# A change to a kernel

A Trainium2 kernel in Tile. Each change is traced through the code before it is run; then its result is given, and at the end why.

## The inputs

From the reference program:

~~~python
D_MODEL = 1024
BATCH = 1
SEQ = 512
DEPTH = 1
GRID_W = 64
CTX_LEN = 256
MIX_WIDTH = D_MODEL
FOURIER_HEAD_DIM = 64
FOURIER_WIDTH = MIX_WIDTH // 4
FOURIER_HEADS = FOURIER_WIDTH // FOURIER_HEAD_DIM
SSD_WIDTH = MIX_WIDTH - FOURIER_WIDTH
SSD_HEAD_DIM = 64
SSD_HEADS = SSD_WIDTH // SSD_HEAD_DIM
SSD_GROUPS = 4
SSD_STATE = 128
GROUP_STATE = SSD_GROUPS * SSD_STATE
CONV_WIDTH = 3
CHUNK = 128
D_FF = 2816
N_MOD = 9
MACARON_WEIGHT = 0.5
EPS = 1e-6
CONV_DIM = GROUP_STATE + SSD_WIDTH + GROUP_STATE
PROJ_WIDTH = FOURIER_WIDTH + SSD_WIDTH + CONV_DIM + 2 * SSD_HEADS
DEPTH_2 = 2
HEAD_DIM = 64
BLOCK = 128
ROPE_THETA = 10000.0
FOX_HEADS = 8
DSA_HEADS = 8
IDX_HEADS = 4
IDX_DIM = 64
DSA_TOPK_MAX = 256
RET_HEADS = 8
SWA_Q_HEADS = 8
SWA_KV_HEADS = 2
SWA_WINDOW = 128
N_BRANCH = 4
BRANCH_WIDTH = 8 * HEAD_DIM
N_IN = sum(COL_SIZES)
_drawn_inputs = setup_inputs
def setup_inputs(seed=0):
    out = dict(first_inputs(seed))
    for name, value in second_inputs(seed + 1).items():
        if name != "x":
            out[name + "_2"] = value
    return out
def setup_inputs(seed=0):
    import zlib
    import numpy as np
    out = dict(_drawn_inputs(seed))
    spreads = {}
    factors = {'conv_b': 2.938,
     'd_skip': 3.075,
     'forget_bias_2': 40.416,
     'ret_norm_2': 6.945,
     'attn_sinks_2': 97.107,
     'ffn_norm_2': 3.054,
     'conv_b_2': 5.849,
     'final_norm_2': 21.71}
    for name, (base, spread) in spreads.items():
        noise = np.random.default_rng([zlib.crc32(name.encode()), seed]).standard_normal(out[name].shape)
        drawn = base * np.exp(spread * noise) if base else spread * noise
        out[name] = jnp.asarray(drawn.astype(out[name].dtype))
    for name, factor in factors.items():
        out[name] = (out[name] * factor).astype(out[name].dtype)
    return out
~~~

## The kernel

This version passes the check below. Parts that the changes do not touch are left out, as marked.

~~~python
from contextlib import ExitStack
import numpy as np
import concourse.bass as bass
import concourse.tile as tile
from concourse import mybir
F32 = mybir.dt.float32
F32R = mybir.dt.float32r
BF16 = mybir.dt.bfloat16
I32 = mybir.dt.int32
AF = mybir.ActivationFunctionType
ALU = mybir.AluOpType
AX = mybir.AxisListType
PSUM = bass.MemoryType.PSUM
D = 1024
T = 512
TC = 256
KT = D // 128
FF = 2816
NF = FF // 128
EPS = 1e-6
# ... lines 21 to 31 stand in the diff
        self.ptags = {a: b.split() for a, b in (x.split(":") for x in spec.split("/"))}
    def ps(self, kind):
        tags = self.ptags[kind]
# ... lines 35 to 49 stand in the diff
            s = slice(a, a + step)
            nc.scalar.copy(hi[:, s], raw[:, s])
            nc.vector.tensor_tensor(lo[:, s], raw[:, s], hi.bitcast(F32)[:, s], op=ALU.subtract)
        return hi, lo
    def mm_fm(self, out, parts, cols):
        nc = self.nc
        ops = []
        for (hi, lo), ldw, c0, m, h in parts:
            for k, (hh, hl) in enumerate(h):
                a = hi[:, k * ldw + c0:k * ldw + c0 + m]
                ops += [(a, hh), (a, hl)]
        for (hi, lo), ldw, c0, m, h in parts:
            ops += [(lo[:, k * ldw + c0:k * ldw + c0 + m], hh) for k, (hh, hl) in enumerate(h)]
        for i, (a, b) in enumerate(ops):
            nc.tensor.matmul(out, a, b[:, cols], start=(i == 0), stop=(i == len(ops) - 1))
    def split(self, hi, lo, src):
        self.nc.scalar.copy(hi, src)
        self.nc.vector.tensor_tensor(lo, src, hi.bitcast(F32), op=ALU.subtract)
    def rsqrt(self, pool, v, shape, q):
        nc = self.nc
        t = pool.tile(shape, I32, name="rq" + q, tag="rq" + q, bufs=2)
        y = pool.tile(shape, F32, name="ry" + q, tag="ry" + q, bufs=2)
        w = pool.tile(shape, F32, name="rw" + q, tag="rw" + q, bufs=2)
        nc.vector.tensor_scalar(t, v.bitcast(I32), 1, None, op0=ALU.logical_shift_right)
        nc.vector.tensor_scalar(y.bitcast(I32), t, -1, 0x5F3759DF, op0=ALU.mult, op1=ALU.add)
        for _ in range(3):
            nc.vector.tensor_tensor(w, y, y, op=ALU.mult)
# ... lines 77 to 92 stand in the diff
        for j in range(n // 128):
# ... lines 94 to 104 stand in the diff
            if shift is None:
                nc.scalar.copy(hh[:, cols], t)
                nc.vector.tensor_tensor(hl[:, cols], t, hh.bitcast(F32)[:, cols], op=ALU.subtract)
            else:
                b = shift[:, k:k + 1]
# ... lines 110 to 123 stand in the diff
        self.wp = es.enter_context(tc.tile_pool(name="wp", bufs=1))
        self.tmp = es.enter_context(tc.tile_pool(name="tmp", bufs=2))
        self.psum = es.enter_context(tc.tile_pool(name="psum", bufs=2, space=PSUM))
        self.pturn = {}
        self.banks("x:px s pt/m:y")
        c = self.const
# ... lines 130 to 140 stand in the diff
                for k in range(KT)]
    def v(self, name):
        a, n = VEC[name]
        return self.vec[:, a:a + n]
    def ada_setup(self):
        nc, c = self.nc, self.const
        cc = c.tile([128, KT, 2], F32, name="cc")
        nc.sync.dma_start(cc, self.I["cc"])
        sc = c.tile([128, KT, 2], F32, name="sc")
        nc.scalar.activation(sc, cc, AF.Silu)
        self.c4 = c.tile([128, KT, 4], F32R, name="c4")
        nc.scalar.copy(self.c4[:, :, 0:2], sc)
        nc.vector.tensor_tensor(self.c4[:, :, 2:4], sc, self.c4.bitcast(F32)[:, :, 0:2], op=ALU.subtract)
        self.comb = c.tile([4, 2], F32, name="comb")
        nc.scalar.dma_start(self.comb, self.I["comb"])
        self.mod = c.tile([128, 9, KT, 2], F32, name="mod")
    def ada_chunk(self, j):
        nc = self.nc
        m, q = divmod(j, 4)
        t = self.ps("a")
        ps = t[0:4, 0:256]
        for a in range(2):
            w = self.wchunk(self.I["ada_w"][j, a])
            for i in range(2):
# ... lines 165 to 179 stand in the diff
        return t
    def mod_gate(self, m, g, name, w, f):
        t = self.const.tile([128, KT], F32, name=name)
        self.nc.vector.scalar_tensor_tensor(t, self.mod[:, m, :, w], f, g, op0=ALU.mult, op1=ALU.mult)
        return t
    def ffn(self, nm, h, y, n, q, groups, pool, side=(), halves=False):
        nc = self.nc
        side = list(side)
        each = -(-len(side) // (NF - 6))
# ... lines 189 to 195 stand in the diff
            else:
                pg = self.proj(self.wchunk(gu[f, 0]), h, n)
                pu = self.proj(self.wchunk(gu[f, 1]), h, n)
            sl = self.tmp.tile([128, 512], F32, name="sl", tag="sl", bufs=2)[:, :n]
            nc.scalar.activation(sl, pg, AF.Silu)
            nc.vector.tensor_tensor(sl, sl, pu, op=ALU.mult)
            for _ in range(each):
                if side:
                    side.pop(0)()
            return sl
        def take(ct, cols, t, fi):
            if fi == 0:
                nc.scalar.copy(y[ct][:, cols], t)
            else:
                nc.vector.tensor_tensor(y[ct][:, cols], y[ct][:, cols], t, op=ALU.add)
# ... lines 211 to 236 left out
        for cols, then in groups:
# ... lines 238 to 246 left out
        nc.scalar.activation(o, ps, AF.Identity, bias=bias, scale=taps[2] if lag == 2 else taps[1])
# ... lines 248 to 254 left out
    def conv_mix(self, ps, n, t, out):
        taps = [self.v(f"cw{j}")[:, t:t + 1] for j in range(3)]
        acc = self.tmp.tile([128, 512], F32, name="sl", tag="sl", bufs=2)
        self.conv3(ps, n, taps, self.v("cb")[:, t:t + 1], acc, 1)
        self.nc.scalar.activation(out, acc[:, :n], AF.Silu)
    def to_tm(self, src, n, dst, pool=None):
# ... lines 261 to 266 left out
    def softplus(self, dtr, nt, pool, q):
# ... lines 268 to 272 left out
        nc.vector.tensor_tensor(x, dtr, self.dtb.unsqueeze(1).to_broadcast(sh), op=ALU.add)
        u = new("spu")
        nc.vector.scalar_tensor_tensor(u, x, -1.0, x, op0=ALU.mult, op1=ALU.max)
        nc.scalar.activation(u, u, AF.Exp, scale=-1.0)
# ... lines 277 to 279 left out
        nc.vector.tensor_tensor(dt, u, x, op=ALU.add)
        da = new("spa")
        nc.vector.tensor_tensor(da, dt, self.na.unsqueeze(1).to_broadcast(sh), op=ALU.mult)
        return dt, da
    def mix_setup(self):
        nc, c = self.nc, self.const
# ... lines 286 to 296 stand in the diff
                self.mm_fm(t[:, cols], [(w, m, 0, m, h)], cols)
        return out
    def proj(self, w, h, n, m=128):
        t = self.ps("x")[:m, :n]
        self.mm_fm(t, [(w, m, 0, m, h)], slice(0, n))
        return t
    def dt_proj(self, h, n, pool, q):
        nc = self.nc
        p = self.proj(self.wchunk(self.I["w_dt"], KT * 24), h, n, 24)
        d = pool.tile([24, n], F32, name="dtf" + q)
        nc.scalar.copy(d, p)
        r = pool.tile([128, n // 128, 24], F32, name="dtr" + q)
        self.to_tm(d, n, r)
        return self.softplus(r, n // 128, pool, q)
    def ctx_states(self, h, pool, hout):
        nc = self.nc
        dt, da = self.dt_proj(h, TC, pool, "c")
# ... lines 314 to 350 left out
    def fourier(self, h, pool, mixt):
        nc, I = self.nc, self.I
# ... lines 353 to 361 left out
        ws = []
# ... lines 363 to 373 left out
        for p in range(2):
# ... lines 375 to 377 left out
            for c in range(4):
                t = self.ps("m")
                nc.tensor.matmul(t[:, :256], u[:, c * 128:(c + 1) * 128], ws[p], start=True, stop=True)
                nc.vector.tensor_copy(us[:, c, p, :], t[:, :256])
        for p in range(2):
            t = self.ps("m")
            for i in range(8):
                a, c = divmod(i, 4)
# ... lines 386 to 392 stand in the diff
        xs = pool.tile([128, 4, 384], F32, name="xsT", tag="xsT", bufs=2)
        bm = pool.tile([128, 4, 256], F32, name="bmT", tag="bmT", bufs=1)
        for u in range(2):
            p = self.proj(self.wchunk(self.I["w_bm"][2 * pr + u]), h, T)
            f = pool.tile([128, T], F32, name="bmF", tag="bmF", bufs=2)
            self.conv_mix(p, T, 10 + 2 * pr + u, f)
            self.to_tm(f, T, bm[:, :, u * 128:(u + 1) * 128])
            bmF.append(f)
        for u in range(3):
            p = self.proj(self.wchunk(self.I["w_xs"][3 * pr + u]), h, T)
            f = pool.tile([128, T], F32, name="xsF", tag="xsF", bufs=2)
            self.conv_mix(p, T, 4 + 3 * pr + u, f)
            self.to_tm(f, T, xs[:, :, u * 128:(u + 1) * 128])
        for u in range(2):
            p = self.proj(self.wchunk(self.I["w_cm"][2 * pr + u]), h, T)
# ... lines 408 to 413 stand in the diff
        def heads(a):
            return a.rearrange("p (h e) -> p h e", e=64)
        hp = [[None] * 4, [None] * 4]
        for d in range(2):
            order = range(4) if d == 0 else range(3, -1, -1)
            cur = h0[d][pr]
            for i, c in enumerate(order):
                hp[d][c] = cur
# ... lines 422 to 433 left out
        for c in range(4):
# ... lines 435 to 439 left out
            for m in (self.le, self.ge):
# ... lines 441 to 443 left out
                cb.append(a)
            xd = []
            for d in range(2):
                a = pool.tile([128, 6, 64], F32, name="xd", tag="xd", bufs=4)
                nc.gpsimd.tensor_tensor(a, heads(xs[:, c, :]), col(dt[:, c, :], d), op=ALU.mult)
                xd.append(a)
            ms = []
            for g in range(2):
# ... lines 452 to 461 stand in the diff
                mm = []
                for d in range(2):
                    a = pool.tile([128, 3, 128], F32, name="mm", tag="mm", bufs=4)
                    nc.vector.tensor_tensor(a, e, cb[d][:, g, :].unsqueeze(1).to_broadcast([128, 3, 128]), op=ALU.mult)
                    mm.append(a)
                ms.append(mm)
# ... lines 468 to 473 left out
            yc = heads(yt)
# ... lines 475 to 477 left out
            for d in range(2):
                yo = self.ps("m")
                for g in range(2):
                    nc.tensor.matmul(yo[:, g * 192:(g + 1) * 192], cmF[g][:, ch], hp[d][c][:, 3 * g:3 * g + 3, :],
# ... lines 482 to 484 left out
                nc.gpsimd.tensor_tensor(yc, yc, a, op=ALU.add)
            nc.vector.tensor_tensor(y[:, c, :], y[:, c, :], yt, op=ALU.mult)
            for g in range(2):
# ... lines 488 to 543 stand in the diff
        s = slice(c * 128, (c + 1) * 128)
        for k in range(k0, k0 + nk):
            b = hi[:, (k - k0) * cw:(k - k0 + 1) * cw]
            nc.tensor.matmul(out, h[k][0][:, s], b, start=(k == 0), stop=False)
            nc.tensor.matmul(out, h[k][1][:, s], b, start=False, stop=False)
# ... lines 549 to 563 stand in the diff
        nc.vector.tensor_scalar(z, u, 2.0, None, op0=ALU.add)
        nc.vector.reciprocal(z, z)
# ... lines 566 to 568 left out
        for j in (15, 13, 11, 9, 7, 5, 3):
            nc.vector.scalar_tensor_tensor(u, u, 2.0 / j, z2, op0=ALU.add, op1=ALU.mult)
        nc.vector.scalar_tensor_tensor(u, u, 2.0, z, op0=ALU.add, op1=ALU.mult)
    def layer_setup(self, pool):
        nc, I = self.nc, self.I
# ... lines 574 to 602 left out
    def proj_tm(self, l, name, j, h, take):
        ws = [self.wchunk(self.I[f"L_{name}"][l, j, a]) for a in range(2)]
# ... lines 605 to 609 left out
    def softmax_pv(self, s, n, negm, sums, hcol, y, ycol, vs, flip):
        nc, p = self.nc, self.at
        e = p.tile([128, T], F32, name="ae", tag="ae", bufs=2)[:, :n]
        nc.scalar.activation(e, s, AF.Exp, bias=negm, scale=-1.0, accum_out=sums[:, hcol:hcol + 1])
        pt = self.ps("t")
# ... lines 615 to 624 left out
    def y_out(self, yps, rec, nh, qt, j0):
# ... lines 626 to 637 left out
        src = t[:, :nj * 128].rearrange("p (j q) -> p j q", j=nj)
        hh, hl = self.yt
        cols = slice(qt * 128, (qt + 1) * 128)
        nc.scalar.copy(hh[:, j0:j0 + nj, cols], src)
        nc.vector.tensor_tensor(hl[:, j0:j0 + nj, cols], src, hh.bitcast(F32)[:, j0:j0 + nj, cols], op=ALU.subtract)
    def dsa_index(self, l, h):
        nc, p = self.nc, self.at
        srcs = [(self.I["L_kB"][l, 0], SLOT, 128), (self.I["L_vB"][l], KT * 76, 76)]
# ... lines 646 to 655 left out
        for ps in pq:
# ... lines 657 to 722 left out
        nc.scalar.activation(u, u, AF.Exp, scale=-1.0)
# ... lines 724 to 729 left out
        ps = self.ps("m")
# ... lines 731 to 789 left out
        def take(i, ps):
            t = p.tile([128, T], F32, name="aq", tag="aq", bufs=4)
            self.rope(ps, t)
            q.append(t)
        self.proj2(l, "qD", h, take)
        return q, k, v, sk, nsk
    def swa(self, q, k, v, sk, nsk):
        nc = self.nc
        for qt in range(4):
# ... lines 799 to 802 left out
            for i in range(4):
                for b in range(2):
                    hd = i + 4 * b
# ... lines 806 to 818 left out
    def ret_proj(self, l, h):
        nc, p = self.nc, self.at
        q, k = [], []
        for nm, tag, dst in (("qC", "aq", q), ("kC", "ak", k)):
            def take(i, ps, tag=tag, dst=dst):
                t = p.tile([128, T], F32, name=tag, tag=tag, bufs=4)
                self.rope(ps, t)
                dst.append(t)
# ... lines 827 to 838 left out
    def ret(self, l, q, k, v, g):
        nc, p = self.nc, self.at
        rb = [p.tile([128, 4, 128], F32, name="rx", tag="rx", bufs=2) for _ in range(2)]
        for t in rb:
            nc.gpsimd.memset(t, 0.0)
        rn = p.tile([128, 512], F32, name="rr", tag="rr", bufs=2)
        nc.scalar.dma_start(rn, self.I["retn"][l])
        cur = None
        for c in range(4):
            ch = slice(c * 128, (c + 1) * 128)
            y = self.ps("y")
            for b in range(2):
# ... lines 851 to 856 left out
                for u in range(4):
                    hd = 2 * u + b
# ... lines 859 to 872 left out
            if c < 3:
# ... lines 874 to 879 left out
                up = self.ps("s")
# ... lines 881 to 884 left out
                for a in range(2):
                    r = slice(64 * a, 64 * a + 64)
                    src = up.rearrange("p (i e) -> p i e", i=4)[r, :, 64 * a:64 * a + 64]
# ... lines 888 to 899 left out
            sq = p.tile(sh, F32, name="aet", tag="aet", bufs=2)
# ... lines 901 to 912 left out
        for ct in cts:
# ... lines 914 to 917 left out
    def branch(self, l, n, first, cts):
        nc = self.nc
        hh, hl = self.yt
        yt = [(hh[:, j, :], hl[:, j, :]) for j in range(4)]
        for ct in cts:
            if ct % 2 == 0:
                self.wb = self.wchunk(self.I["L_br"][l, n, ct // 2])
            pb = self.ps("x")
            self.mm_fm(pb, [(self.wb, 256, (ct % 2) * 128, 128, yt)], slice(0, T))
            e, m = self.sg[n, ct], self.merged[ct]
            if first:
                nc.vector.scalar_tensor_tensor(m, e, 1.0, pb, op0=ALU.add, op1=ALU.mult)
            else:
                nc.vector.scalar_tensor_tensor(e, e, 1.0, pb, op0=ALU.add, op1=ALU.mult)
# ... lines 932 to 938 stand in the diff
            if a < 4:
                self.gates(l, n, h, range(a + 4, a + 6))
    def attention(self, l, h):
# ... lines 942 to 946 left out
        def take(i, ps):
            t = self.at.tile([128, T], F32, name="aq", tag="aq", bufs=4)
            self.rope(ps, t)
            qB.append(t)
        self.proj2(l, "qB", h, take)
# ... lines 952 to 956 left out
        self.banks("x:px s pt/m:y")
    def ffn2(self, l, h, x, groups, pool):
# ... lines 959 to 965 stand in the diff
                ps = first.pop(0) if first else self.proj(self.wchunk(up[f, u]), h, T)
                ft = f + u * NF
                o = pool.tile([128, T], F32, name=f"cv{u}", tag=f"cv{u}", bufs=2)
                self.conv3(ps, T, [vb[f"w{j}"][:, ft:ft + 1] for j in range(3)], vb["b"][:, ft:ft + 1], o, 2)
                cv.append(o)
            nc.scalar.activation(cv[0], cv[0], AF.Silu)
            nc.vector.tensor_tensor(cv[0], cv[0], cv[1], op=ALU.mult)
            return cv[0]
        def take(ct, cols, t, fi):
            nc.vector.tensor_tensor(x[ct][:, cols], x[ct][:, cols], t, op=ALU.add)
        self.ffn_down(self.I["L_dn"][l], tile_, T, "x", groups, pool, take)
    def tiles(self, pool, n, q):
        return [pool.tile([128, n], F32, name=f"{q}{k}") for k in range(KT)]
    def run(self):
        tc, nc, I = self.tc, self.nc, self.I
        H = (slice(0, 256), slice(256, 512))
# ... lines 982 to 1056 stand in the diff
            gm = self.mod_gate(5, self.v("mxpost"), "gm", 0, 1.0)
            g2 = self.mod_gate(8, self.v("f2post"), "g2", 0, 0.5)
            s2 = self.mod_scale(7, self.v("f2pre"), "s2", 0)
            def after_mix(c):
                def f():
# ... lines 1062 to 1069 stand in the diff
                def after_ffn(c):
                    def f():
                        self.post_norm_add(x, y, c, g2)
                        self.norm_split(x, c, h, self.v("an0"))
                        for k in range(KT):
                            nc.sync.dma_start(lx[0][k][:, c], x[k][:, c])
                    return f
                self.ffn("f2", h, y, T, "x", [(c, after_ffn(c)) for c in H], fp, halves=True)
            rb.close()
            self.layer_setup(es.enter_context(tc.tile_pool(name="lc", bufs=1)))
            for l in range(2):
# ... lines 1081 to 1084 left out
                with tc.tile_pool(name="at", bufs=1) as self.at:
# ... lines 1086 to 1090 left out
                with tc.tile_pool(name="mh", bufs=1) as mh:
# ... lines 1092 to 1100 left out
                def after_layer(c):
                    def f():
                        if l == 0:
                            self.norm_split(x, c, h, self.v("an1"))
                            for k in range(KT):
                                nc.sync.dma_start(lx[1][k][:, c], x[k][:, c])
                        else:
                            self.final(x, c)
                    return f
# ... lines 1110 to 1115 stand in the diff
        g = self.v("final")
        for k in range(KT):
# ... lines 1118 to 1121 left out
    cols, at = [], 0
# ... lines 1123 to 1127 left out
    return np.ascontiguousarray(np.concatenate(cols, axis=1))
# ... lines 1129 to 1144 left out
def mix_consts():
    t = np.arange(128)
    a, b = t[:, None], t[None, :]
    tri = np.stack([a > b, a < b, a <= b, a >= b, a == b], axis=1).astype(np.float32)
# ... lines 1149 to 1159 left out
    return dict(tri=tri, dft_d=dd, dft_c=np.ascontiguousarray(c), dft_s=np.ascontiguousarray(s))
# ... lines 1161 to 1163 left out
def layer_consts():
# ... lines 1165 to 1175 left out
    le = (n[:, None] <= n[None, :]).astype(np.float32)
# ... lines 1177 to 1241 left out
    ins = {k: nc.dram_tensor(k, a.shape, mybir.dt.from_np(a.dtype), kind="ExternalInput").ap()
           for k, a in arrays.items()}
# ... lines 1244 to 1248 left out
~~~

## The check

Each version is built for the chip and then run in the instruction-level simulator with its race detector on. The run must end, and the outputs must be finite and agree with the reference within bounds. A version can fail by a data race, a semaphore race, a deadlock, NaN or inf, wrong values, a read of memory that it has not written, or a refusal by the build. The simulator fills memory that was never written with NaN and refuses most reads of bytes that still belong to an earlier tile. Tile gives a tile its slot at its first write; tiles of one tag take their slots in the order in which the code first writes them, while other ready work may be reordered; a deadlock over slots is found when the kernel is built.

## Change 1, to the kernel above

~~~diff
--- before.py
+++ after.py
@@ -21,11 +21,13 @@
 SLOT = 1024
 FCS = (8, 8, 2, 4)
 RING = 10
-AHEAD = 400
+AHEAD = 480
+AHEADS = (440, 480, 480, 480)
+SUM = 4
 class K:
     def __init__(self, tc, I, O):
         self.tc, self.nc, self.I, self.O = tc, tc.nc, I, O
-        self.keep = {}
+        self.early = None
     def bcast(self, ap, n):
         return ap.to_broadcast([ap.shape[0], n])
     def banks(self, spec):
@@ -35,15 +37,18 @@
         i = self.pturn[kind] = self.pturn.get(kind, 0) + 1
         t = tags[i % len(tags)]
         return self.psum.tile([128, 512], F32, name=t, tag=t, bufs=2)
-    def wchunk(self, src, n=SLOT, parts=1, pool=None):
-        nc = self.nc
-        raw = self.wp.tile([128, SLOT], F32, name="raw", tag="raw", bufs=3)
+    def wchunk(self, src, n=SLOT, parts=1, pool=None, bufs=2):
+        nc = self.nc
+        if self.early is None:
+            raw = self.wp.tile([128, SLOT], F32, name="raw", tag="raw", bufs=3)
+        else:
+            raw = self.early.tile([128, SLOT], F32, name="eraw", tag="eraw", bufs=6)
         if pool is None:
             hi = self.wp.tile([128, SLOT], F32R, name="whi", tag="whi", bufs=4)
             lo = self.wp.tile([128, SLOT], F32R, name="wlo", tag="wlo", bufs=4)
         else:
-            hi = pool.tile([128, SLOT], F32R, name="xhi", tag="xhi", bufs=2)
-            lo = pool.tile([128, SLOT], F32R, name="xlo", tag="xlo", bufs=2)
+            hi = pool.tile([128, SLOT], F32R, name="xhi", tag="xhi", bufs=bufs)
+            lo = pool.tile([128, SLOT], F32R, name="xlo", tag="xlo", bufs=bufs)
         nc.sync.dma_start(raw[:, :n], src)
         step = n // parts
         for a in range(0, n, step):
@@ -77,16 +82,21 @@
             nc.vector.scalar_tensor_tensor(w, w, -0.5, v, op0=ALU.mult, op1=ALU.mult)
             nc.vector.scalar_tensor_tensor(y, w, 1.5, y, op0=ALU.add, op1=ALU.mult)
         return y
-    def rstd(self, tiles, cols):
+    def rstd(self, tiles, cols, run=SUM):
         nc = self.nc
         n = cols.stop - cols.start
         ps = self.ps("m")
+        acc = None
         for i, x in enumerate(tiles):
-            sq = self.tmp.tile([128, 256], F32, name="nsq", tag="nsq", bufs=4)
-            nc.scalar.activation(sq[:, :n], x[:, cols], AF.Square)
-            for j in range(n // 128):
-                nc.tensor.matmul(ps[:, j:j + 1], sq[:, j * 128:(j + 1) * 128], self.ones[:, 0:1],
-                                 start=(i == 0 and j == 0), stop=(i == KT - 1), skip_group_check=True)
+            sq = self.tmp.tile([128, 256], F32, name="nsq", tag="nsq", bufs=4)[:, :n]
+            nc.scalar.activation(sq, x[:, cols], AF.Square)
+            if i % run:
+                nc.vector.tensor_tensor(sq, sq, acc, op=ALU.add)
+            acc = sq
+            if i % run == run - 1:
+                for j in range(n // 128):
+                    nc.tensor.matmul(ps[:, j:j + 1], sq[:, j * 128:(j + 1) * 128], self.ones[:, 0:1],
+                                     start=(i == run - 1 and j == 0), stop=(i == KT - 1), skip_group_check=True)
         v = self.tmp.tile([128, 2], F32, name="nv", tag="nv", bufs=2)
         nc.vector.tensor_scalar(v, ps[:, 0:2], 1.0 / D, EPS, op0=ALU.mult, op1=ALU.add)
         r = self.rsqrt(self.tmp, v, [128, 2], "n")
@@ -94,11 +104,11 @@
             nc.tensor.matmul(ps[:, 256 + j * 128:384 + j * 128], r[:, j:j + 1].to_broadcast([128, 128]), self.ident,
                              start=True, stop=True)
         return ps[:, 256:256 + n]
-    def norm_split(self, tiles, cols, h, s, shift=None, r=None):
+    def norm_split(self, tiles, cols, h, s, shift=None, r=None, ks=range(KT)):
         nc = self.nc
         n = cols.stop - cols.start
         r = self.rstd(tiles, cols) if r is None else r
-        for k in range(KT):
+        for k in ks:
             t = self.tmp.tile([128, 256], F32, name="nt", tag="nt", bufs=2)[:, :n]
             nc.vector.scalar_tensor_tensor(t, tiles[k][:, cols], s[:, k:k + 1], r, op0=ALU.mult, op1=ALU.mult)
             hh, hl = h[k]
@@ -110,14 +120,24 @@
                 nc.scalar.activation(hh[:, cols], t, AF.Identity, bias=b, scale=1.0)
                 nc.vector.scalar_tensor_tensor(hl[:, cols], t, b, hh.bitcast(F32)[:, cols],
                                                op0=ALU.add, op1=ALU.subtract)
-    def post_norm_add(self, x, y, cols, G):
+    def post_norm_add(self, x, y, cols, G, r=None, ks=range(KT)):
         nc = self.nc
         n = cols.stop - cols.start
-        r = self.rstd(y, cols)
-        for k in range(KT):
+        r = self.rstd(y, cols) if r is None else r
+        for k in ks:
             t = self.tmp.tile([128, 256], F32, name="nt", tag="nt", bufs=2)[:, :n]
             nc.vector.scalar_tensor_tensor(t, y[k][:, cols], G[:, k:k + 1], r, op0=ALU.mult, op1=ALU.mult)
             nc.vector.tensor_tensor(x[k][:, cols], x[k][:, cols], t, op=ALU.add)
+    def norm_steps(self, x, y, c, G, h, s, shift, xd):
+        r = {}
+        def put():
+            for k in range(KT):
+                self.nc.sync.dma_start(xd[k][:, c], x[k][:, c])
+        out = [lambda: r.update(p=self.rstd(y, c))]
+        out += [lambda k=k: self.post_norm_add(x, y, c, G, r["p"], range(k, k + 2)) for k in range(0, KT, 2)]
+        out += [lambda: r.update(n=self.rstd(x, c))]
+        out += [lambda k=k: self.norm_split(x, c, h, s, shift, r["n"], range(k, k + 2)) for k in range(0, KT, 2)]
+        return out + [put]
     def setup(self, es):
         tc, nc, I = self.tc, self.nc, self.I
         self.const = es.enter_context(tc.tile_pool(name="const", bufs=1))
@@ -130,11 +150,9 @@
         self.ones = c.tile([128, 128], F32, name="ones")
         nc.vector.memset(self.ones, 1.0)
         self.tri = c.tile([128, 5, 128], F32, name="tri")
-        nc.scalar.dma_start(self.tri, I["tri"])
         self.gt, self.lt, self.le, self.ge, self.ident = (self.tri[:, j, :] for j in range(5))
         nv = I["vec"].shape[1]
         self.vec = c.tile([128, nv], F32, name="vec")
-        nc.scalar.dma_start(self.vec, I["vec"])
         self.x = []
     def hl(self, pool, n, q):
         return [(pool.tile([128, n], F32R, name=f"hh{q}{k}"), pool.tile([128, n], F32R, name=f"hl{q}{k}"))
@@ -165,15 +183,24 @@
                 for k in range(4):
                     nc.tensor.matmul(ps, self.c4[:, 4 * a + k, :], w[i][:, k * 256:(k + 1) * 256],
                                      start=(a == 0 and i == 0 and k == 0), stop=(a == 1 and i == 1 and k == 3))
-        sb = self.tmp.tile([128, 256], F32, name="nt", tag="nt", bufs=2)[:4]
-        nc.vector.tensor_copy(sb, ps)
-        for u in range(2):
-            nc.tensor.matmul(t[:, 256 + 2 * u:258 + 2 * u], sb[:, u * 128:(u + 1) * 128], self.comb,
-                             start=True, stop=True)
-        b = self.v("ada_b")[:, m * KT + 2 * q:m * KT + 2 * q + 2]
-        nc.vector.tensor_tensor(self.mod[:, m, 2 * q:2 * q + 2, :],
-                                t[:, 256:260].rearrange("p (a b) -> p a b", b=2),
-                                b.unsqueeze(2).to_broadcast([128, 2, 2]), op=ALU.add)
+        sb = self.ap.tile([4, 256], F32, name="asb", tag="asb", bufs=2)
+        nc.scalar.copy(sb, ps)
+        def end():
+            for u in range(2):
+                nc.tensor.matmul(t[:, 256 + 2 * u:258 + 2 * u], sb[:, u * 128:(u + 1) * 128], self.comb,
+                                 start=True, stop=True)
+            b = self.v("ada_b")[:, m * KT + 2 * q:m * KT + 2 * q + 2]
+            nc.vector.tensor_tensor(self.mod[:, m, 2 * q:2 * q + 2, :],
+                                    t[:, 256:260].rearrange("p (a b) -> p a b", b=2),
+                                    b.unsqueeze(2).to_broadcast([128, 2, 2]), op=ALU.add)
+        return end
+    def ada_steps(self, js):
+        ends = []
+        def step(j):
+            ends.append(self.ada_chunk(j))
+            if len(ends) > 1:
+                ends.pop(0)()
+        return [lambda j=j: step(j) for j in js] + [lambda: ends.pop(0)()]
     def mod_scale(self, m, g, name, w):
         t = self.const.tile([128, KT], F32, name=name)
         self.nc.vector.scalar_tensor_tensor(t, self.mod[:, m, :, w], 1.0, g, op0=ALU.add, op1=ALU.mult)
@@ -189,7 +216,7 @@
         gu = self.I[nm + "_gu"]
         first = []
         if halves:
-            first = self.proj_halves([(gu[f, u], SLOT, 128) for f in range(2) for u in range(2)], h)
+            first = self.proj_halves([(gu[f, u], SLOT, 128) for f in range(3) for u in range(2)], h, pool)
         def tile_(f):
             if first:
                 pg, pu = first.pop(0), first.pop(0)
@@ -286,11 +313,12 @@
         self.dtb = c.tile([128, 24], F32, name="dtb")
         nc.scalar.dma_start(self.dtb, self.I["dtb"])
         self.na = c.tile([128, 24], F32, name="na")
-        nc.scalar.dma_start(self.na, self.I["alog"])
-        nc.scalar.activation(self.na, self.na, AF.Exp)
+        a = self.tmp.tile([128, 256], F32, name="nt", tag="nt", bufs=2)[:, :24]
+        nc.scalar.dma_start(a, self.I["alog"])
+        nc.scalar.activation(self.na, a, AF.Exp)
         nc.vector.tensor_scalar(self.na, self.na, -1.0, None, op0=ALU.mult)
-    def proj_halves(self, srcs, h):
-        ws = [self.wchunk(a, n) for a, n, _ in srcs]
+    def proj_halves(self, srcs, h, pool=None):
+        ws = [self.wchunk(a, n, pool=pool if i > 3 else None) for i, (a, n, _) in enumerate(srcs)]
         out = [self.ps("x")[:m] for _, _, m in srcs]
         for cols in (slice(0, 256), slice(256, 512)):
             for w, t, (_, _, m) in zip(ws, out, srcs):
@@ -386,7 +414,7 @@
                 nc.tensor.matmul(t, us[:, c, p, a * 128:(a + 1) * 128], (cl, sl)[a][:, c, :],
                                  start=(i == 0), stop=(i == 7))
             self.split(mixt[p][0], mixt[p][1], t)
-    def ssd_pair(self, pr, h, pool, dt, dav, h0, y, sq):
+    def ssd_pair(self, pr, h, pool, dt, dav, h0, y, sq, before, after):
         nc = self.nc
         dec, ecs, tot, wst = dav
         bmF, cmF = [], []
@@ -408,6 +436,7 @@
             f = pool.tile([128, T], F32, name="cmF", tag="cmF", bufs=2)
             self.conv_mix(p, T, 2 * pr + u, f)
             cmF.append(f)
+        before()
         hd = slice(6 * pr, 6 * pr + 6)
         def col(t, d):
             return t[:, d * 12 + 6 * pr:d * 12 + 6 * pr + 6].unsqueeze(2).to_broadcast([128, 6, 64])
@@ -452,10 +481,14 @@
                 dps = self.ps("m")
                 for d in range(2):
                     v = pool.tile([128, 3, 128], F32, name="vv", tag="vv", bufs=3)
-                    for r in range(3):
-                        hh = d * 12 + 6 * pr + 3 * g + r
-                        nc.vector.tensor_scalar(v[:, r, :], (self.le, self.ge)[d], self.da[:, c, hh:hh + 1], None,
-                                                op0=ALU.mult)
+                    hh = d * 12 + 6 * pr + 3 * g
+                    if d == 0:
+                        nc.vector.tensor_tensor(v, self.le.unsqueeze(1).to_broadcast([128, 3, 128]),
+                                                self.da[:, c, hh:hh + 3].unsqueeze(2).to_broadcast([128, 3, 128]),
+                                                op=ALU.mult)
+                    else:
+                        for r in range(3):
+                            nc.scalar.mul(v[:, r, :], self.ge, self.da[:, c, hh + r:hh + r + 1])
                     nc.tensor.matmul(dps[:, :384], (self.gt, self.lt)[d], v, start=(d == 0), stop=(d == 1))
                 e = pool.tile([128, 3, 128], F32, name="ee", tag="ee", bufs=2)
                 nc.scalar.activation(e, dps[:, :384].rearrange("p (r l) -> p r l", r=3), AF.Exp)
@@ -488,56 +521,70 @@
                 junk = pool.tile([128, 192], F32, name="junk", tag="junk", bufs=1)
                 nc.scalar.activation(junk, y[:, c, g * 192:(g + 1) * 192], AF.Square,
                                      accum_out=sq[:, c, 2 * pr + g:2 * pr + g + 1])
+            if pr and c == 2:
+                after(0)
+    def mix_begin(self, h, pool):
+        nc = self.nc
+        self.dsk = pool.tile([128, 12], F32, name="dsk")
+        nc.scalar.dma_start(self.dsk, self.I["dskip"])
+        self.gn = pool.tile([128, 4, 192], F32, name="gn")
+        nc.scalar.dma_start(self.gn, self.I["ssdn"])
+        self.dt, self.da = self.dt_proj(h, T, pool, "x")
+        t = self.ps("m")
+        pv = t[:, :288].rearrange("p (k c e) -> p k c e", k=3, c=4)
+        for c in range(4):
+            for d in range(2):
+                s = slice(d * 12, d * 12 + 12)
+                nc.tensor.matmul(pv[:, 0, c, s], (self.gt, self.lt)[d], self.da[:, c, s], start=True, stop=True)
+                nc.tensor.matmul(pv[:, 1, c, s], (self.le, self.ge)[d], self.da[:, c, s], start=True, stop=True)
+            nc.tensor.matmul(pv[:, 2, c, :], self.ones, self.da[:, c, :], start=True, stop=True)
+        dav = pool.tile([128, 3, 4, 24], F32, name="dav")
+        nc.scalar.activation(dav, pv, AF.Exp)
+        wst = pool.tile([128, 4, 24], F32, name="wst")
+        nc.vector.tensor_tensor(wst, dav[:, 0], self.dt, op=ALU.mult)
+        self.davs = (dav[:, 0], dav[:, 1], dav[:, 2], wst)
+        self.ys = [pool.tile([128, 4, 384], F32, name=f"y{pr}") for pr in range(2)]
+        self.mix_z(0, h)
+    def mix_z(self, pr, h):
+        nc = self.nc
+        ts = [self.ps("x")[:, :384] for _ in range(4)]
+        for j in range(4):
+            w = self.wchunk(self.I["w_z"][pr, j], 2 * 384)
+            for c in range(4):
+                self.mm_tm(ts[c], w, h, c, 384, 2 * j, 2)
+        for c in range(4):
+            nc.scalar.activation(self.ys[pr][:, c, :], ts[c], AF.Silu)
     def mix(self, h, mixt, h0):
         nc, tc = self.nc, self.tc
+        ys, gn = self.ys, self.gn
         with tc.tile_pool(name="ssd", bufs=1) as pool:
-            self.dsk = pool.tile([128, 12], F32, name="dsk")
-            nc.scalar.dma_start(self.dsk, self.I["dskip"])
-            gn = pool.tile([128, 4, 192], F32, name="gn")
-            nc.scalar.dma_start(gn, self.I["ssdn"])
-            dt, self.da = self.dt_proj(h, T, pool, "x")
-            t = self.ps("m")
-            pv = t[:, :288].rearrange("p (k c e) -> p k c e", k=3, c=4)
-            for c in range(4):
-                for d in range(2):
-                    s = slice(d * 12, d * 12 + 12)
-                    nc.tensor.matmul(pv[:, 0, c, s], (self.gt, self.lt)[d], self.da[:, c, s], start=True, stop=True)
-                    nc.tensor.matmul(pv[:, 1, c, s], (self.le, self.ge)[d], self.da[:, c, s], start=True, stop=True)
-                nc.tensor.matmul(pv[:, 2, c, :], self.ones, self.da[:, c, :], start=True, stop=True)
-            dav = pool.tile([128, 3, 4, 24], F32, name="dav")
-            nc.scalar.activation(dav, pv, AF.Exp)
-            wst = pool.tile([128, 4, 24], F32, name="wst")
-            nc.vector.tensor_tensor(wst, dav[:, 0], dt, op=ALU.mult)
-            davs = (dav[:, 0], dav[:, 1], dav[:, 2], wst)
             sq = pool.tile([128, 4, 4], F32, name="sq")
-            ys = []
-            for pr in range(2):
-                y = pool.tile([128, 4, 384], F32, name=f"y{pr}")
-                ts = [self.ps("x")[:, :384] for _ in range(4)]
-                for j in range(4):
-                    w = self.wchunk(self.I["w_z"][pr, j], 2 * 384)
-                    for c in range(4):
-                        self.mm_tm(ts[c], w, h, c, 384, 2 * j, 2)
-                for c in range(4):
-                    nc.scalar.activation(y[:, c, :], ts[c], AF.Silu)
-                self.ssd_pair(pr, h, pool, dt, davs, h0, y, sq)
-                ys.append(y)
-                rs = pool.tile([128, 4, 2], F32, name="rs", tag="rs", bufs=2)
-                nc.vector.tensor_scalar(rs, sq[:, :, 2 * pr:2 * pr + 2], 1.0 / 192, EPS, op0=ALU.mult, op1=ALU.add)
-                rs = self.rsqrt(pool, rs, [128, 4, 2], "g")
-                for c in range(4):
-                    for g in range(2):
-                        s = slice(g * 192, (g + 1) * 192)
-                        nc.vector.scalar_tensor_tensor(y[:, c, s], y[:, c, s], rs[:, c, g:g + 1],
-                                                       gn[:, 2 * pr + g, :], op0=ALU.mult, op1=ALU.mult)
+            before = lambda: None
             for pr in range(2):
                 y = ys[pr]
-                for u in range(3):
-                    t = self.ps("m")
-                    for c in range(4):
-                        nc.tensor.transpose(t[:, c * 128:(c + 1) * 128], y[:, c, u * 128:(u + 1) * 128], self.ident)
-                    i = 2 + 3 * pr + u
-                    self.split(mixt[i][0], mixt[i][1], t)
+                if pr:
+                    self.mix_z(pr, h)
+                def after(c0, pr=pr, y=y):
+                    cs = slice(c0, c0 + 2)
+                    rs = pool.tile([128, 2, 2], F32, name="rs", tag="rs", bufs=2)
+                    nc.vector.tensor_scalar(rs, sq[:, cs, 2 * pr:2 * pr + 2], 1.0 / 192, EPS, op0=ALU.mult, op1=ALU.add)
+                    rs = self.rsqrt(pool, rs, [128, 2, 2], "g")
+                    for c in range(2):
+                        for g in range(2):
+                            s = slice(g * 192, (g + 1) * 192)
+                            nc.vector.scalar_tensor_tensor(y[:, c0 + c, s], y[:, c0 + c, s], rs[:, c, g:g + 1],
+                                                           gn[:, 2 * pr + g, :], op0=ALU.mult, op1=ALU.mult)
+                    cols = slice(c0 * 128, c0 * 128 + 256)
+                    for u in range(3):
+                        t = self.ps("m")[:, :256]
+                        for c in range(2):
+                            nc.tensor.transpose(t[:, c * 128:(c + 1) * 128], y[:, c0 + c, u * 128:(u + 1) * 128],
+                                                self.ident)
+                        i = 2 + 3 * pr + u
+                        self.split(mixt[i][0][:, cols], mixt[i][1][:, cols], t)
+                self.ssd_pair(pr, h, pool, self.dt, self.davs, h0, y, sq, before, after)
+                before = lambda after=after: [after(0), after(2)]
+            after(2)
     def mm_tm(self, out, w, h, c, cw, k0, nk):
         nc = self.nc
         hi, lo = w
@@ -549,15 +596,18 @@
         for k in range(k0, k0 + nk):
             b = lo[:, (k - k0) * cw:(k - k0 + 1) * cw]
             nc.tensor.matmul(out, h[k][0][:, s], b, start=False, stop=(k == KT - 1))
-    def out_proj(self, src, h, groups, take):
-        for ct in range(4):
-            take(ct, slice(0, T), self.proj(self.wchunk(src[ct]), h, T))
-        ws = [self.wchunk(src[4 + j]) for j in range(4)]
+    def out_proj(self, src, h, groups, take, pool=None):
+        ws = []
+        for ct in range(KT):
+            if pool is None and ct < 4:
+                take(ct, slice(0, T), self.proj(self.wchunk(src[ct]), h, T))
+            else:
+                ws.append(self.wchunk(src[ct], pool=pool if ct > 3 else None, bufs=4))
         for cols, then in groups:
-            for j in range(4):
+            for j, w in enumerate(ws):
                 t = self.ps("x")[:, :cols.stop - cols.start]
-                self.mm_fm(t, [(ws[j], 128, 0, 128, h)], cols)
-                take(4 + j, cols, t)
+                self.mm_fm(t, [(w, 128, 0, 128, h)], cols)
+                take(KT - len(ws) + j, cols, t)
             then()
     def log1p_exp(self, u, z, z2):
         nc = self.nc
@@ -932,7 +982,7 @@
                 nc.vector.tensor_tensor(m, m, e, op=ALU.add)
     def merged_branch(self, l, n, first, h, attend):
         self.gates(l, n, h, range(4))
-        with self.tc.high_priority(offset=AHEAD):
+        with self.tc.high_priority(offset=AHEADS[n]):
             attend()
         for a in (0, 2, 4, 6):
             self.branch(l, n, first, range(a, a + 2))
@@ -959,7 +1009,7 @@
         nc = self.nc
         vb = {**{f"w{j}": self.v(f"L{l}w{j}") for j in range(3)}, "b": self.v(f"L{l}b")}
         up = self.I["L_up"][l]
-        first = self.proj_halves([(up[f, u], SLOT, 128) for f in range(2) for u in range(2)], h)
+        first = self.proj_halves([(up[f, u], SLOT, 128) for f in range(3) for u in range(2)], h, pool)
         def tile_(f):
             cv = []
             for u in range(2):
@@ -982,75 +1032,53 @@
         with ExitStack() as es:
             self.setup(es)
             self.banks("x:px s/m:pt y/a:px s")
-            self.ada_setup()
             h = self.hl(es.enter_context(tc.tile_pool(name="hp", bufs=1)), T, "x")
             xd = tc.dram_tile([KT, 128, T], F32, name="xd0")
-            rm = ExitStack()
-            hp = rm.enter_context(tc.tile_pool(name="hcp", bufs=1, side="right"))
-            hc = self.hl(hp, TC, "c")
+            cc = slice(0, TC)
+            rh = ExitStack()
+            hc = self.hl(rh.enter_context(tc.tile_pool(name="hcp", bufs=1, side="right")), TC, "c")
             ra = ExitStack()
             xa = ra.enter_context(tc.tile_pool(name="xa", bufs=1, side="right"))
             x, y = self.tiles(xa, T, "xa"), self.tiles(xa, T, "ya")
-            for k in range(KT):
-                nc.scalar.dma_start(x[k], I["xT"][k])
-            cc = slice(0, TC)
-            with tc.tile_pool(name="xc0", bufs=1) as cp:
-                xc = self.tiles(cp, TC, "xc")
-                for k in range(KT):
-                    nc.scalar.dma_start(xc[k], I["cT"][k])
-                r = [self.rstd(x, c) for c in H]
-                rc = self.rstd(xc, cc)
-                for q in range(4):
-                    self.ada_chunk(q)
-                    self.ada_chunk(4 + q)
-                s = [self.mod_scale(1, self.v("f1pre"), f"s1{w}", w) for w in range(2)]
-                for i, c in enumerate(H):
-                    self.norm_split(x, c, h, s[0], self.mod[:, 0, :, 0], r[i])
-                self.norm_split(xc, cc, hc, s[1], self.mod[:, 0, :, 1], rc)
+            with tc.tile_pool(name="st", bufs=1) as self.ap:
+                with tc.high_priority(offset=AHEAD):
+                    self.ada_setup()
+                    self.start(self.ap, x, h, H)
             self.banks("x:px s pt/m:y/a:y")
-            K1 = {}
-            def later():
-                K1["g"] = [self.mod_gate(2, self.v("f1post"), f"g1{w}", w, 0.5) for w in range(2)]
-                K1["s"] = [self.mod_scale(4, self.v("mxpre"), f"sm{w}", w) for w in range(2)]
-            def after(c):
-                def f():
-                    if not K1:
-                        later()
-                    self.post_norm_add(x, y, c, K1["g"][0])
-                    self.norm_split(x, c, h, K1["s"][0], self.mod[:, 3, :, 0])
-                    for k in range(KT):
-                        nc.sync.dma_start(xd[k][:, c], x[k][:, c])
-                return f
-            with tc.tile_pool(name="ffa", bufs=1) as fp:
-                self.ffn("f1", h, y, T, "x", [(c, after(c)) for c in H], fp,
-                         [lambda j=j: self.ada_chunk(j) for j in range(8, 36)])
-            ra.close()
+            with tc.tile_pool(name="ffa", bufs=1) as self.ap:
+                self.ffn("f1", h, y, T, "x", [(c, lambda: None) for c in H], self.ap,
+                         [lambda: self.ctx_norm(self.ap, hc)] + self.ada_steps(range(8, 36)))
             self.mix_setup()
-            with tc.tile_pool(name="cp", bufs=1) as cp:
+            g1 = [self.mod_gate(2, self.v("f1post"), f"g1{w}", w, 0.5) for w in range(2)]
+            sm = [self.mod_scale(4, self.v("mxpre"), f"sm{w}", w) for w in range(2)]
+            with tc.tile_pool(name="cp", bufs=1) as cp, tc.tile_pool(name="ffc", bufs=1) as fp:
                 xc, yc = self.tiles(cp, TC, "xc"), self.tiles(cp, TC, "yc")
-                hd = self.hl(cp, TC, "d")
                 for k in range(KT):
                     nc.scalar.dma_start(xc[k], I["cT"][k])
                 def after_ctx():
-                    self.post_norm_add(xc, yc, cc, K1["g"][1])
-                    self.norm_split(xc, cc, hd, K1["s"][1], self.mod[:, 3, :, 1])
-                with tc.tile_pool(name="ffc", bufs=1) as fp:
-                    self.ffn("f1", hc, yc, TC, "c", [(cc, after_ctx)], fp)
-                rm.close()
-                rn = ExitStack()
-                mp = rn.enter_context(tc.tile_pool(name="mp", bufs=1, side="right"))
-                hout = [[mp.tile([128, 6, 64], F32, name=f"h0{d}{p}") for p in range(2)] for d in range(2)]
-                mixt = [(mp.tile([128, T], F32R, name=f"mh{i}"), mp.tile([128, T], F32R, name=f"ml{i}"))
-                        for i in range(2)] + h[2:]
-                self.banks("x:px s/m:pt y")
-                with tc.tile_pool(name="fop", bufs=1) as fp:
+                    self.post_norm_add(xc, yc, cc, g1[1])
+                    self.norm_split(xc, cc, hc, sm[1], self.mod[:, 3, :, 1])
+                steps = []
+                for c in H:
+                    steps += self.norm_steps(x, y, c, g1[0], h, sm[0], self.mod[:, 3, :, 0], xd)
+                self.ffn("f1", hc, yc, TC, "c", [(cc, after_ctx)], fp, steps)
+            ra.close()
+            rn = ExitStack()
+            mp = rn.enter_context(tc.tile_pool(name="mp", bufs=1))
+            hout = [[mp.tile([128, 6, 64], F32, name=f"h0{d}{p}") for p in range(2)] for d in range(2)]
+            mixt = [(mp.tile([128, T], F32R, name=f"mh{i}"), mp.tile([128, T], F32R, name=f"ml{i}"))
+                    for i in range(2)] + h[2:]
+            self.banks("x:px s/m:pt y")
+            with tc.tile_pool(name="ssa", bufs=1) as sp:
+                with tc.tile_pool(name="fop", bufs=1) as fp, tc.tile_pool(name="csp", bufs=1) as gp:
+                    self.mix_begin(h, sp)
+                    self.ctx_states(hc, gp, hout)
                     self.fourier(h, fp, mixt)
-                with tc.tile_pool(name="csp", bufs=1) as fp:
-                    self.ctx_states(hd, fp, hout)
-            self.mix(h, mixt, hout)
+                rh.close()
+                self.mix(h, mixt, hout)
             self.banks("x:px s pt/m:y")
             rb = ExitStack()
-            xb = rb.enter_context(tc.tile_pool(name="xb", bufs=1))
+            xb = rb.enter_context(tc.tile_pool(name="xb", bufs=1, side="right"))
             x, y = self.tiles(xb, T, "xb"), self.tiles(xb, T, "yb")
             for k in range(KT):
                 nc.sync.dma_start(x[k], xd[k])
@@ -1062,8 +1090,9 @@
                     self.post_norm_add(x, y, c, gm)
                     self.norm_split(x, c, h, s2, self.mod[:, 6, :, 0])
                 return f
-            self.out_proj(I["w_out"], mixt, [(c, after_mix(c)) for c in H],
-                          lambda ct, c, t: nc.scalar.copy(y[ct][:, c], t))
+            with tc.tile_pool(name="wo", bufs=1) as wo:
+                self.out_proj(I["w_out"], mixt, [(c, after_mix(c)) for c in H],
+                              lambda ct, c, t: nc.scalar.copy(y[ct][:, c], t), wo)
             rn.close()
             lx = [tc.dram_tile([KT, 128, T], F32, name=f"xd{l + 1}") for l in range(2)]
             with tc.tile_pool(name="ffb", bufs=1) as fp:
@@ -1110,6 +1139,69 @@
                 with tc.tile_pool(name="ffl", bufs=1) as fp:
                     self.ffn2(l, h, x, [(c, after_layer(c)) for c in H], fp)
                 rx.close()
+    def start(self, pool, x, h, H):
+        nc = self.nc
+        for k in range(KT):
+            nc.sync.dma_start(x[k], self.I["xT"][k])
+        nc.sync.dma_start(self.tri, self.I["tri"])
+        nc.sync.dma_start(self.vec, self.I["vec"])
+        self.early = pool
+        self.s1 = [self.const.tile([128, KT], F32, name=f"s1{w}") for w in range(2)]
+        sq = self.start_squares(pool, x)
+        ends = [[self.ada_chunk(q), self.ada_chunk(4 + q)] for q in range(2)]
+        self.start_norm(pool, x, sq)
+        for q in range(4):
+            for f in ends[q]:
+                f()
+            ks = slice(2 * q, 2 * q + 2)
+            for w in range(2):
+                nc.vector.scalar_tensor_tensor(self.s1[w][:, ks], self.mod[:, 1, ks, w], 1.0, self.v("f1pre")[:, ks],
+                                               op0=ALU.add, op1=ALU.mult)
+            for k in (2 * q, 2 * q + 1):
+                t = pool.tile([128, T], F32, name="st", tag="st", bufs=2)
+                nc.scalar.activation(t, self.xr[k], AF.Identity, bias=self.mod[:, 0, k, 0:1], scale=self.s1[0][:, k:k + 1])
+                self.split(h[k][0], h[k][1], t)
+            if q < 2:
+                ends.append([self.ada_chunk(q + 2), self.ada_chunk(q + 6)])
+        self.early = None
+    def start_squares(self, pool, x):
+        nc = self.nc
+        acc = None
+        for k in range(KT):
+            sq = pool.tile([128, T], F32, name="ssq", tag="ssq", bufs=3)
+            nc.scalar.activation(sq, x[k], AF.Square)
+            if acc is not None:
+                nc.vector.tensor_tensor(sq, sq, acc, op=ALU.add)
+            acc = sq
+        return acc
+    def start_norm(self, pool, x, acc):
+        nc = self.nc
+        ps = self.ps("m")
+        for j in range(4):
+            nc.tensor.matmul(ps[:, j:j + 1], acc[:, j * 128:(j + 1) * 128], self.ones[:, 0:1], start=True, stop=True)
+        v = pool.tile([128, 4], F32, name="sv")
+        nc.vector.tensor_scalar(v, ps[:, 0:4], 1.0 / D, EPS, op0=ALU.mult, op1=ALU.add)
+        rt = self.rsqrt(pool, v, [128, 4], "s")
+        r = self.ps("m")
+        for j in range(4):
+            nc.tensor.matmul(r[:, j * 128:(j + 1) * 128], rt[:, j:j + 1].to_broadcast([128, 128]), self.ident,
+                             start=True, stop=True)
+        rs = pool.tile([128, T], F32, name="srs")
+        nc.vector.tensor_copy(rs, r)
+        self.xr = []
+        for k in range(KT):
+            self.xr.append(pool.tile([128, T], F32, name=f"xr{k}"))
+            nc.gpsimd.tensor_tensor(self.xr[k], x[k], rs, op=ALU.mult)
+    def ctx_norm(self, pool, hc):
+        nc = self.nc
+        cc = slice(0, TC)
+        xc = []
+        for a in range(2):
+            t = pool.tile([128, SLOT], F32, name="xhi", tag="xhi", bufs=2)
+            for k in range(4):
+                xc.append(t[:, k * TC:(k + 1) * TC])
+                nc.sync.dma_start(xc[-1], self.I["cT"][4 * a + k])
+        self.norm_split(xc, cc, hc, self.s1[1], self.mod[:, 0, :, 1])
     def final(self, x, c):
         nc = self.nc
         r = self.rstd(x, c)
~~~

### Trace

1. Hunks in order.
- Constants: `AHEADS`, `SUM = 4`, `self.early`; priorities only.
- `wchunk`: tag `eraw` (bufs 6) in the early pool; `bufs` argument for `xhi`/`xlo`.
- `rstd`: squares summed in `nsq` tiles in runs of 4, matmuls at i = 3 and 7.
- `norm_split`, `post_norm_add`: `ks`, `r` arguments; `norm_steps` builds 11 closures.
- `setup`: DMAs of `tri` and `vec` move to `start`.
- `ada_chunk`: `sb` is tag `asb` (bufs 2), tail deferred as `end`; `ada_steps`.
- `ffn`, `ffn2`, `proj_halves`: six chunks, two from `pool` (`xhi`, `xlo`), six PSUM "x" tiles.
- `mix_setup`: `alog` through an `nt` tile.
- `ssd_pair`: `before`/`after` hooks; `vv` by one broadcast multiply or `nc.scalar.mul`.
- `mix_begin`, `mix_z`, `mix`: split up; norm, transpose and `split` into `mixt` per pair of chunks.
- `out_proj`: eight chunks held, four in pool `wo`.
- `run`, `start*`, `ctx_norm`: new order, pools, `hc` reused for `hd`.

2. `rstd`. i=0 writes a square, i=1..3 add `acc`, i=3 issues j=0 with start, j=1 without. The start clears the bank's bits, so column 1 overwrites, as the Trainium skill page "PSUM — Partial Sum Buffer" states. i=4 begins afresh (`i % run` is 0), i=7 accumulates onto both columns. Two `nsq` tiles are live at once out of 4. The sum covers all eight tiles.

3. `start`, PSUM. Spec `a:px s`, each tag 2 slots. `pturn["a"]` counts from 1: chunk 0 takes s, chunk 4 px, chunk 1 s, chunk 5 px. All four slots are held until the `end` closures. `start_norm` uses "m" = `pt y`: ps takes y, r takes pt, free. After q=0's ends, chunks 2 (s) and 6 (px) take the released slots; after q=1's, chunks 3 and 7.

4. `start`, tag `asb`, bufs 2. Four `ada_chunk` calls run before any `end`: `nc.scalar.copy(sb, ps)` for chunks 0, 4, 1, 5. The readers of `sb` are the matmuls in `end`. Chunk 1's copy needs a slot released by chunk 0's `end`, written later in the code. Is that a cycle? Chunk 0's `end` matmuls need `sb` of chunk 0, `comb`, and `t` of chunk 0, already held. None depends on chunk 1's copy. Other ready work may be reordered, so they can be placed first; first writes of `asb` stay in order 0, 4, 1, 5. Chunk 5's copy likewise waits for chunk 4's `end`. Chunk 2's copy follows chunk 1's `end`. The chain is acyclic. Weights: two `wchunk` per chunk, each released by its own main matmuls, `whi` 4 slots.

5. Writers before readers in `start`. `x`, `tri`, `vec` are loaded at the top; `ada_setup` runs earlier and reads only `cc`, `comb`. `ident` is first read in `start_norm`, `ada_b` in `end`. At trip q, `mod[:, 1, ks]` comes from chunk 4+q (m=1) and `mod[:, 0, k]` from chunk q (m=0), both ended in that trip. `ends[2]`, `ends[3]` are appended at q=0, 1. `s1` is filled over four trips. The activation computes `xr*s + shift` with [128,1] scale and bias, equal to the old formula. In `start_norm` four single matmuls each overwrite their own column; the GpSimd multiply reads `rs` in SBUF, copied out of PSUM.

6. First `ffn`. Side length 1+28+1 = 30, `each` = ceil(30/16) = 2, done after 15 of 22 tiles. Spec `m:y/a:y`, two slots. Trip f=0: `ctx_norm` takes y for `rstd` and releases it after `norm_split`; then chunk 8 takes y. Chunk 9 takes the second, then chunk 8 ends; chunk 10 takes the freed slot. Two live at most, `asb` too. `ctx_norm` takes two `xhi` tiles, all 4×256 = 1024 columns written; `halves` is false here, so no other `xhi` user is printed. `groups` callbacks are empty, so "m" is not used against the held chunks by printed lines; `ffn_down` is left out.

7. Context `ffn`. Steps 2×11 = 22, `each` = 2, done in 11 tiles. `rstd(y)` holds a y slot through four `post_norm_add` steps, `rstd(x)` takes the other. Next half repeats after release. `g1`, `sm` read `mod` rows 2, 4 and 3 (chunks 8–19), all ended. `h` is rewritten after its last use in the first `ffn`. `after_ctx` writes `hc` in place; the up-projections that read `hc` precede it, as in `after_ffn` with `h`, and Tile orders the write after them. `xd` is written by `put` before the reload. `ra` opened last on the right closes first, then `rh`.

8. `mix`: `mixt[2:]` aliases `h[2:]`. Is `h` overwritten while still needed? pr=0: `before` is empty, `if pr and c == 2` is false. pr=1: `mix_z(1, h)`, then the `w_bm`, `w_xs`, `w_cm` projections, then `before()`, which writes `mixt[2..4]`. `fourier` and `mix_begin` read `h` earlier. `before()` stands after `cmF.append(f)`, the last printed read of `h`. The lambda binds pr=0's `after` by default argument. pr=1's `after(0)` runs at c=2 when `sq[:, 0:2, 2:4]` is written; the final `after(2)` follows c=3. Index `i` covers 2..7, both column halves. `sq` columns 0:2 were filled in pr=0. `self.dt`, `dsk`, `ys` live in `ssa`, open around `mix`.

9. "m" slots at `after(0)` inside the c loop: spec `m:pt y`; each `t` is released by its `split`, and the trip's `yo` tiles are consumed before the hook. `mix_z` takes four "x" tiles over `px s`, exactly four slots; `dt_proj`'s tile is released by its copy first.

10. `vv`: d=0 gives `le[p,l]*da[p,hh+r]`, the old value; both inputs start at partition 0. d=1 uses `nc.scalar.mul` with a [128,1] operand; ScalarE takes a per-partition scale, per the Trainium skill page "ScalarE: Activation LUTs". Tile orders the three writes before the matmul.

11. `proj_halves` with six sources: "x" = `px s pt`, six slots, six tiles, two per tag. Weights: i ≤ 3 fill four `whi` slots, i = 4, 5 fill two `xhi`. `tile_` pops two per f for f=0..2 and frees them. Preceding `after_mix` uses y only. `dsa_index` passes no pool. The bank spec before `ffn2` is the printed `x:px s pt/m:y`; whether `ffn_down` holds "x" tiles early is left out.

12. `out_proj`: with `wo`, ct 0–3 in `whi` (4), ct 4–7 in `xhi` (bufs 4); index `8-8+j` = j. With no pool, index 4+j as before. `raw` is released by the split.

13. Space per partition: `st` holds `eraw` 24 KiB, `xr` 16, `ssq` 6, `st` 4, `srs` 2, `asb` 2, `sv` and `rsqrt` tiles small, about 54 KiB, beside `h` 32, `hc` 16, `xa` 32, `wp` 44: 178 KiB plus `tmp` about 10 and `const` with `tri` 2.5 and `vec` unprinted, near 195 of about 208. `wo` adds 32 KiB beside `xb` 32, `h` 32, `wp` 44, `mp` 14. The context phase gains `xa` 32 and loses `hd` 16; `ffc`, `fop`, `csp` sizes are left out, so those totals cannot be formed.

14. No printed line yields a fault. The open risks are space in the context and `fop`+`csp` phases and the `asb` slots of step 4, which resolve by reordering. The riskiest new access is the write into `mixt[2..4]`, aliasing `h`, closed by `before()` standing after the last projection. A pass is expected.

Verdict before the run: it passes the check (chance of passing: 66 in 100).

### Result

The version passed the check.

## Why change 1 passed

A near version was refused by the build:

~~~text
ValueError: I-330 (InstTensorTensor): ins[1], tensor 'pt_324', is in PSUM, which the Pool engine (nc.gpsimd) cannot read or write, and the compiler refuses it. Issue this instruction on nc.vector or nc.scalar, or give it a tensor in SBUF
  line 1335, in kernel: K(tc, ins, out).run()
  line 1045, in run: self.start(self.ap, x, h, H)
  line 1151, in start: self.start_norm(pool, x, sq)
  line 1191, in start_norm: nc.gpsimd.tensor_tensor(self.xr[k], x[k], r, op=ALU.mult)
~~~

From that version to this one:

~~~diff
--- before.py
+++ after.py
@@ -22,5 +22,6 @@
 FCS = (8, 8, 2, 4)
 RING = 10
-AHEAD = 400
+AHEAD = 480
+AHEADS = (440, 480, 480, 480)
 SUM = 4
 class K:
@@ -521,5 +522,5 @@
                 nc.scalar.activation(junk, y[:, c, g * 192:(g + 1) * 192], AF.Square,
                                      accum_out=sq[:, c, 2 * pr + g:2 * pr + g + 1])
-            if c == 2:
+            if pr and c == 2:
                 after(0)
     def mix_begin(self, h, pool):
@@ -583,6 +584,6 @@
                         self.split(mixt[i][0][:, cols], mixt[i][1][:, cols], t)
                 self.ssd_pair(pr, h, pool, self.dt, self.davs, h0, y, sq, before, after)
-                before = lambda after=after: after(2)
-            before()
+                before = lambda after=after: [after(0), after(2)]
+            after(2)
     def mm_tm(self, out, w, h, c, cw, k0, nk):
         nc = self.nc
@@ -982,5 +983,5 @@
     def merged_branch(self, l, n, first, h, attend):
         self.gates(l, n, h, range(4))
-        with self.tc.high_priority(offset=AHEAD):
+        with self.tc.high_priority(offset=AHEADS[n]):
             attend()
         for a in (0, 2, 4, 6):
@@ -1186,8 +1187,10 @@
             nc.tensor.matmul(r[:, j * 128:(j + 1) * 128], rt[:, j:j + 1].to_broadcast([128, 128]), self.ident,
                              start=True, stop=True)
+        rs = pool.tile([128, T], F32, name="srs")
+        nc.vector.tensor_copy(rs, r)
         self.xr = []
         for k in range(KT):
             self.xr.append(pool.tile([128, T], F32, name=f"xr{k}"))
-            nc.gpsimd.tensor_tensor(self.xr[k], x[k], r, op=ALU.mult)
+            nc.gpsimd.tensor_tensor(self.xr[k], x[k], rs, op=ALU.mult)
     def ctx_norm(self, pool, hc):
         nc = self.nc
~~~

The most fragile spot is the last loop of the new `start_norm`. `r = self.ps("m")` is a tile of the pool opened with `space=PSUM`, and TensorE writes the broadcast norm factors into it. The near version passed it straight to `nc.gpsimd.tensor_tensor(self.xr[k], x[k], r, op=ALU.mult)`. The build refused I-330 because `ins[1]`, tensor 'pt_324', is in PSUM. The tag fits the code: the bank spec is `m:pt y`, and counting from 1 gives `ps` the tag y and `r` the tag pt.

The rule is that GpSimd can neither read nor write PSUM. The message states it, and the Trainium skill page "PSUM — Partial Sum Buffer" states the same, so the two agree.

This version allocates `rs = pool.tile([128, T], F32, name="srs")` in SBUF and fills it with `nc.vector.tensor_copy(rs, r)`, on an engine that may read PSUM. The four matmuls cover 4 × 128 = 512 columns, all of `r`. The multiply then reads `x[k]` and `rs` and writes `self.xr[k]`, all in SBUF. The other printed readers of a norm factor held in PSUM, `norm_split` and `post_norm_add`, are protected by running on `nc.vector`. The refusal came at build time, so no program existed; the check does not run this version on a chip.

The trace in hindsight. The forecast was right. Step 5 decided it: "the GpSimd multiply reads `rs` in SBUF, copied out of PSUM". Step 14 ranked the `mixt` aliasing and space above that access; the near version was refused at this multiply. The aliasing risk was real as well: the near version's `if c == 2:` calls `after(0)` at pr=0, which writes `mixt[2..4]`, that is `h[2..4]`, before pr=1 reads `h`; the refusal came first, so no run shows that fault.

Two steps hold small slips that do not touch the verdict. Step 1 calls the constants "priorities only", but `SUM` sets the run length in `rstd` and `self.early` selects the pool of `raw`. Step 7 has `g1` and `sm` read row 3 of `mod`; they read rows 2 and 4, and row 3 is the shift passed to `norm_split`.

The result settles the open doubts for the build and the simulator: the four `asb` tiles on two slots of step 4 gave no slot deadlock, and the space of step 13 fitted. Step 4 rested on reordering. Steps 6, 7 and 11 rested on the left-out `ffn_down`, steps 8 and 9 on left-out lines of `ssd_pair`, and step 13 on unprinted sizes and an estimate for `tmp`.

To carry over. When a change puts a new elementwise instruction on `nc.gpsimd`, trace each operand back to its pool; a matmul result from `self.ps` must first be brought to an SBUF tile by VectorE or ScalarE (here by a copy), or the instruction issued on `nc.vector` or `nc.scalar`, as the message puts it.
